# A change to a kernel

A Trainium2 kernel in Tile for eight cores. Each change is traced through the code before it is run; then its result is given, and at the end why.

## The inputs

From the reference program:

~~~python
D_MODEL = 2048
BATCH = 1
SEQ = 256
DEPTH = 1
CHUNK = 64
D_PLE = 256
FOX_HEAD_DIM = 64
FOX_WIDTH = D_MODEL // 2
FOX_HEADS = FOX_WIDTH // FOX_HEAD_DIM
Q_BLOCK = 128
SSD_HEAD_DIM = 64
SSD_WIDTH = D_MODEL // 2
SSD_HEADS = SSD_WIDTH // SSD_HEAD_DIM
SSD_GROUPS = 2
SSD_STATE = 128
SSD_CONV = 4
SSD_CONV_DIM = SSD_WIDTH + 2 * SSD_GROUPS * SSD_STATE
MIX_WIDTH = FOX_WIDTH + SSD_WIDTH
IN_SPLITS = [
    FOX_WIDTH,
    FOX_WIDTH,
    FOX_WIDTH,
    FOX_HEADS,
    SSD_WIDTH,
    SSD_GROUPS * SSD_STATE,
    SSD_GROUPS * SSD_STATE,
    SSD_WIDTH,
    SSD_HEADS,
]
IN_COLS = int(sum(IN_SPLITS))
D_FF = 5632
FFN_CONV = 3
EPS = 1e-6
kernel_name = "hybrid_fox_ssd_convffn_ple"
_drawn_inputs = setup_float32
def setup_float32(seed: int = 0) -> dict:
    key = jax.random.key(0)
    ks = jax.random.split(key, 24)
    f32 = jnp.float32
    def nrm(k, shape, scale):
        return jax.random.normal(k, shape, f32) * scale
    def gain(k, shape):
        return 1.0 + 0.05 * jax.random.normal(k, shape, f32)
    dt0 = jnp.exp(jax.random.uniform(ks[8], (DEPTH, SSD_HEADS), f32,
                                     np.log(1e-3).astype(np.float32), np.log(1e-1).astype(np.float32)))
    dt_bias = dt0 + jnp.log(-jnp.expm1(-dt0))
    return {
        "x": jax.random.normal(ks[0], (BATCH, SEQ, D_MODEL), f32),
        "p": jax.random.normal(ks[1], (DEPTH, BATCH, SEQ, D_PLE), f32),
        "mix_norm_w": gain(ks[2], (DEPTH, D_MODEL)),
        "w_in": nrm(ks[3], (DEPTH, D_MODEL, IN_COLS), D_MODEL ** -0.5),
        "fox_forget_bias": jax.random.uniform(ks[4], (DEPTH, FOX_HEADS), f32, 1.0, 4.0),
        "ssd_conv_w": nrm(ks[5], (DEPTH, SSD_CONV, SSD_CONV_DIM), SSD_CONV ** -0.5),
        "ssd_conv_b": nrm(ks[6], (DEPTH, SSD_CONV_DIM), 0.02),
        "ssd_dt_bias": dt_bias,
        "ssd_A_log": jnp.log(jax.random.uniform(ks[7], (DEPTH, SSD_HEADS), f32, 1.0, 16.0)),
        "ssd_D": gain(ks[9], (DEPTH, SSD_HEADS)),
        "ssd_norm_w": gain(ks[10], (DEPTH, SSD_WIDTH)),
        "w_out": nrm(ks[11], (DEPTH, MIX_WIDTH, D_MODEL), MIX_WIDTH ** -0.5),
        "ffn_norm_w": gain(ks[12], (DEPTH, D_MODEL)),
        "w_gate_up": nrm(ks[13], (DEPTH, D_MODEL, 2 * D_FF), D_MODEL ** -0.5),
        "ffn_conv_w": nrm(ks[14], (DEPTH, FFN_CONV, D_FF), FFN_CONV ** -0.5),
        "ffn_conv_b": nrm(ks[15], (DEPTH, D_FF), 0.02),
        "w_down": nrm(ks[16], (DEPTH, D_FF, D_MODEL), D_FF ** -0.5),
        "ple_norm_w": gain(ks[17], (DEPTH, D_MODEL)),
        "w_ple_gate": nrm(ks[18], (DEPTH, D_MODEL, D_MODEL), D_MODEL ** -0.5),
        "w_ple_proj": nrm(ks[19], (DEPTH, D_PLE, D_MODEL), D_PLE ** -0.5),
        "final_norm_w": gain(ks[20], (D_MODEL,)),
    }
def setup_float32(seed=0):
    import zlib
    import numpy as np
    out = dict(_drawn_inputs(seed))
    spreads = {}
    factors = {'ssd_conv_b': 3.428, 'ffn_conv_b': 6.964, 'ple_norm_w': 8.0}
    for name, (base, spread) in spreads.items():
        noise = np.random.default_rng([zlib.crc32(name.encode()), seed]).standard_normal(out[name].shape)
        drawn = base * np.exp(spread * noise) if base else spread * noise
        out[name] = __import__('jax').numpy.asarray(drawn.astype(out[name].dtype))
    for name, factor in factors.items():
        out[name] = (out[name] * factor).astype(out[name].dtype)
    return out
def setup_inputs():
    return {k: jnp.asarray(v).astype(jnp.bfloat16) for k, v in setup_float32(0).items()}
~~~

## The kernel

This version passes the check below. Parts that the changes do not touch are left out, as marked.

~~~python
from contextlib import ExitStack
from concourse import mybir
import concourse.bass as bass
ALU = mybir.AluOpType
AF = mybir.ActivationFunctionType
AX = mybir.AxisListType
AXES = ("core_a", "core_b", "hbm")
EPS = 1e-6
NEG = -1e30
DEPTH = 4
CS = (0, 128, 384)
def input_shard_spec():
    return {
        "fox_forget_bias": (None, AXES),
        "ssd_dt_bias": (None, AXES),
        "ssd_A_log": (None, AXES),
        "ssd_D": (None, AXES),
        "ssd_norm_w": (None, AXES),
        "w_out": (None, None, AXES),
        "ffn_norm_w": (None, AXES),
        "ffn_conv_w": (None, None, AXES),
        "ffn_conv_b": (None, AXES),
# ... lines 23 to 28 left out
class VF:
    def __init__(self, f):
        self.f = f
        self.b = f[:].bitcast(mybir.dt.bfloat16)
    def __getitem__(self, i):
        return self.b[i]
def kernel(tc, ins, outs):
    nc = tc.nc
    bf = mybir.dt.bfloat16
    f32 = mybir.dt.float32
    out = outs[0]
    V, S, G, T = nc.vector, nc.scalar, nc.gpsimd, nc.tensor
# ... lines 41 to 46 left out
    rot = (pid + 1) & 3
    src = pid // 2
    srcr = (src + 3) & 3
    groups = [list(range(8))]
    with tc.sbuf_pool(name="w", bufs=1) as W, tc.sbuf_pool(name="wk", bufs=2) as K2, \
            tc.sbuf_pool(name="wk1", bufs=1) as K1, \
            tc.psum_pool(name="mm", bufs=5) as PM, tc.psum_pool(name="mx", bufs=3) as PX, ExitStack() as es:
        ee = ExitStack()
        E = ee.enter_context(tc.sbuf_pool(name="early", bufs=1))
        win = ins["w_in"][0].rearrange("(k p) c -> p k c", p=128)
        xv = ins["x"][0].rearrange("(t p) d -> p t d", p=128)
        xt = E.tile([128, 2, 2048], bf, name="xt")
        nc.sync.dma_start(out=xt[:, 0, :], in_=xv[:, 0, :])
        pr = W.tile([18, 128], bf, name="pr")
        S.dma_start(out=pr[0:16, :], in_=ins["mix_norm_w"][0].rearrange("(a b) -> a b", b=128))
        wfd = E.tile([128, 2, 32], bf, name="wfd")
        xo = W.tile([128, 2, 256], bf, name="xo")
        def const(name, dt, base, fill, pattern, cm, op):
            c = W.tile([128, 128], dt, name=name)
            G.memset(c[:], base)
            G.affine_select(out=c[:], in_=c[:], pattern=pattern, compare_op=op, fill=fill, base=0,
                            channel_multiplier=cm)
            return c
        idb = const("idb", bf, 0.0, 1.0, [[-1, 128]], 1, ALU.not_equal)
        mhalf = W.tile([128, 1], f32, name="mhalf")
        G.memset(mhalf[:], -0.5)
        idf = const("idf", f32, 0.0, 1.0, [[-1, 128]], 1, ALU.not_equal)
        wrm = W.tile([128, 512], bf, name="wrm")
        V.memset(wrm[:], 0.0)
        cbz = W.tile([128, 512], bf, name="cbz")
        V.memset(cbz[:], 0.0)
        on_h = W.tile([128, 128], bf, name="on_h")
        V.memset(on_h[:], 0.5)
        hp = W.tile([128, 4, 2], bf, name="hp")
        cvr = E.tile([4, 512], bf, name="cvr")
        pr2 = W.tile([5, 128], bf, name="pr2")
# ... lines 83 to 85 left out
        fcr = E.tile([4, 768], bf, name="fcr")
        cw = ins["ssd_conv_w"][0]
        cb = ins["ssd_conv_b"]
        wi = [E.tile([128, 16, 256], bf, name="wi%d" % i) for i in range(3)]
        offs = (pid * 256 + 3088, pid * 256, rot * 256 + grp * (4624 - 2048) + 2048)
        chain = []
        def wload(out, in_):
            d = nc.sync.dma_start(out=out, in_=in_)
            if len(chain) >= DEPTH:
                tc.add_manual_dep(d.ins, chain[-DEPTH].ins.name,
                                  mybir.DependencyInfo(mybir.DependencyClass.Sync, mybir.DependencyReason.DATA), reason="prefetch depth")
            chain.append(d)
        def wi_load(i, a, b):
            wload(wi[i][:, a:b, :], win[:, a:b, bass.ds(offs[i], 256)])
        wi_load(0, 0, 8)
        nc.sync.dma_start(out=xt[:, 1, :], in_=xv[:, 1, :])
        nc.sync.dma_start(out=xo[:], in_=xv[:, :, bass.ds(pid * 256, 256)])
        nc.sync.dma_start(out=pr[16:18, :], in_=ins["mix_norm_w"][0, bass.ds(pid * 256, 256)].rearrange("(a b) -> a b", b=128))
        wrow = ins["w_in"][0, bass.ds(pid * 256, 256), :].rearrange("(k p) c -> p k c", p=128)
        nc.sync.dma_start(out=wfd[:, :, 0:16], in_=wrow[:, :, 3072:3088])
        nc.sync.dma_start(out=wfd[:, :, 16:32], in_=wrow[:, :, 5648:5664])
        wi_load(0, 8, 16)
        for a, m, o in ((0, 128, pid * 128), (128, 384, grp * 128 + 1024)):
            nc.sync.dma_start(out=cvr[:, a:a + m], in_=cw[:, bass.ds(o, m)])
        wi_load(1, 0, 8)
        for a, m, o in ((0, 128, pid * 128), (128, 384, grp * 128 + 1024)):
            nc.sync.dma_start(out=cbz[0:1, a:a + m], in_=cb[:, bass.ds(o, m)])
        for i, p in enumerate(("fox_forget_bias", "ssd_dt_bias", "ssd_A_log", "ssd_D")):
            nc.sync.dma_start(out=hp[:, i, :], in_=ins[p][0].partition_broadcast(128))
        wi_load(1, 8, 16)
        wi_load(2, 0, 8)
        wi_load(2, 8, 16)
        nc.sync.dma_start(out=fcr[0:3, 0:704], in_=ins["ffn_conv_w"][0])
        nc.sync.dma_start(out=fcr[3:4, 0:704], in_=ins["ffn_conv_b"][0:1, :])
        wo = W.tile([128, 16, 256], bf, name="wo")
# ... lines 121 to 123 left out
        wgu = W.tile([128, 16, 2, 704], bf, name="wgu")
        wguv = ins["w_gate_up"][0].rearrange("(k p) c -> p k c", p=128)
        for a, b in ((0, 384), (384, 704)):
            for g in range(2):
                for c in range(0, 16, 2):
                    wload(wgu[:, c:c + 2, g, a:b], wguv[:, c:c + 2, bass.ds(pid * 704 + (g * 5632 + a), b - a)])
        wd = W.tile([128, 8, 6, 256], bf, name="wd")
        V.memset(wd[64:128, :, 5, :], 0.0)
# ... lines 132 to 136 left out
        pt = W.tile([128, 2, 256], bf, name="pt")
        wload(pt[:], ins["p"][0, 0].rearrange("(t p) d -> p t d", p=128))
        wpp = W.tile([128, 2, 256], bf, name="wpp")
        wload(wpp[:], ins["w_ple_proj"][0].rearrange("(k p) c -> p k c", p=128))
        fnb = W.tile([128, 256], bf, name="fnb")
# ... lines 142 to 146 left out
        oc2 = W.tile([128, 1], bf, name="oc2")
        V.memset(oc2[:], 1.0 / 2048)
        oc4 = W.tile([128, 1], bf, name="oc4")
        V.memset(oc4[:], 4.0 / 2048)
        oc1 = W.tile([128, 1], bf, name="oc1")
        V.memset(oc1[:], 1.0 / 1024)
        uc = E.tile([128, 3, 259], bf, name="uc")
        V.memset(uc[:, :, 0:3], 0.0)
        gs = W.tile([128, 6, 258], bf, name="gs")
        V.memset(gs[:], 0.0)
        es.enter_context(tc.manual_schedule(engines={mybir.EngineType.PE, mybir.EngineType.DVE, mybir.EngineType.Activation,
                                             mybir.EngineType.Pool}))
        def warm(n):
            ps = PM.tile([128, 512], f32, name="pm")
            for i in range(n):
                T.matmul(ps[:], wrm[:, 0:128], wrm[:], start=True, stop=True)
        warm(7)
        prT = W.tile([128, 32], f32, name="prT")
        mixw, mixo, ffw, plw, sdw = prT[:, 0:16], prT[:, 16:18], prT[:, 18:20], prT[:, 20:22], prT[:, 22:23]
        def mix_cols():
            ps = PX.tile([128, 32], bf, name="px")
            T.transpose(ps[:, 0:16], pr[0:16, :], idb[0:16, 0:16])
            V.tensor_copy(prT[:, 0:16], ps[:, 0:16])
        def mixo_cols():
            ps = PX.tile([128, 32], bf, name="px")
            T.transpose(ps[:, 0:18], pr[:], idb[0:18, 0:18])
            V.tensor_copy(mixo, ps[:, 16:18])
        ssq = W.tile([128, 2], f32, name="ssq")
        rsc = W.tile([128, 2], f32, name="rsc")
        hT = E.tile([128, 16, 256], bf, name="hT")
        rsb = W.tile([128, 2, 128], f32, name="rsb")
        junk = E.tile([128, 2048], bf, name="junk")
        def xprep(t):
            tsl = slice(t * 128, t * 128 + 128)
            for g in range(4):
                ps = PM.tile([128, 4, 128], bf, name="pm")
                for k in range(4):
                    kk = 4 * g + k
                    T.transpose(ps[:, k, :], xt[:, t, kk * 128:(kk + 1) * 128], idb[:])
                V.tensor_tensor(out=hT[:, 4 * g:4 * g + 4, tsl], in0=ps[:],
                                in1=mixw[:, 4 * g:4 * g + 4].unsqueeze(2).to_broadcast([128, 4, 128]), op=ALU.mult)
            S.activation(junk[:], xt[:, t, :], AF.Square, accum_out=ssq[:, t:t + 1])
            V.tensor_scalar(ssq[:, t:t + 1], ssq[:, t:t + 1], 1.0 / 2048, EPS, ALU.mult, ALU.add)
            G.tensor_tensor(out=rsc[:, t:t + 1], in0=ssq[:, t:t + 1], in1=mhalf[:], op=ALU.pow)
        def xstat(t):
            ps = PX.tile([128, 128], f32, name="px")
            T.matmul(ps[:], rsc[:, t:t + 1].to_broadcast([128, 128]), idf[:], start=True, stop=True)
            S.copy(rsb[:, t, :], ps[:])
        def rs(t, n):
            return rsb[:, t, :].unsqueeze(1).to_broadcast([128, n, 128])
        z4 = W.tile([128, 2, 4], f32, name="z4")
        cat = W.tile([128, 2, 6], f32, name="cat")
        chl = W.tile([128, 2, 2, 6], bf, name="chl")
        sp, dA = cat[:, :, 0:4], cat[:, :, 4:6]
        e4 = W.tile([128, 2, 4], f32, name="e4")
        Ah = W.tile([128, 2], f32, name="Ah")
        hb = hp[:, 0:2, :].rearrange("p a b -> p (a b)")
        xoT = W.tile([128, 2, 256], bf, name="xoT")
        wfs = E.tile([128, 2, 32], bf, name="wfs")
        sF = E.tile([128, 8, 2, 4], f32, name="sF")
        rxF = E.tile([128, 8, 8], f32, name="rxF")
        z8 = W.tile([128, 2, 4], f32, name="z8")
        def alltoall(dst, src, stream):
            with tc.collective(replica_groups=groups, shared_outs=[dst], sems=1, stream=stream) as cc:
                (recv,) = cc.sems
                inc = cc.remote_dma_broadcast_einops(dst, src, remote_sem=recv, rearrange="R P S F -> S P R F")
                cc.wait_inc(recv, inc, acquire=[dst])
        def gates_mm():
            mixo_cols()
            ps = PX.tile([128, 2, 256], bf, name="px")
            for j in range(2):
                for t in range(2):
                    T.transpose(ps[:, j, t * 128:t * 128 + 128], xo[:, t, j * 128:j * 128 + 128], idb[:])
            S.copy(xoT[:], ps[:])
            V.tensor_tensor(out=wfs[:], in0=wfd[:], in1=mixo.unsqueeze(2).to_broadcast([128, 2, 32]), op=ALU.mult)
            pf = PX.tile([128, 2, 32], f32, name="px")
            for t in range(2):
                for j in range(2):
                    T.matmul(pf[:, t, :], xoT[:, j, t * 128:t * 128 + 128], wfs[:, j, :], start=(j == 0), stop=(j == 1))
            for c in (0, 2):
                V.tensor_copy(sF[:, :, :, c:c + 2].rearrange("p d t c -> p t d c"),
                              pf[:, :, 8 * c:8 * c + 16].rearrange("p t (d c) -> p t d c", c=2))
            alltoall(rxF[:], sF[:].rearrange("p d t c -> p d (t c)"), "f")
        def gates_a():
            V.tensor_reduce(z8[:].rearrange("p t c -> p (t c)"), rxF[:].rearrange("p r f -> p f r"), AX.X, ALU.add)
            for t in range(2):
                V.scalar_tensor_tensor(z4[:, t, :], z8[:, t, :], rsc[:, t:t + 1], hb, ALU.mult, ALU.add)
            V.tensor_scalar(z4[:, :, 0:2], z4[:, :, 0:2], -1.0, None, ALU.mult)
            V.scalar_tensor_tensor(e4[:], z4[:], -1.0, z4[:], ALU.mult, ALU.max)
            S.activation(e4[:], e4[:], AF.Exp, scale=-1.0)
            S.activation(Ah[:], hp[:, 2, :], AF.Exp)
            S.activation(e4[:], e4[:], AF.Ln, bias=1.0)
        def gates_b():
            V.scalar_tensor_tensor(sp, z4[:], 0.0, e4[:], ALU.max, ALU.add)
            for t in range(2):
                V.scalar_tensor_tensor(dA[:, t, :], sp[:, t, 2:4], -1.0, Ah[:], ALU.mult, ALU.mult)
            V.tensor_copy(chl[:, 0, :, :], cat[:])
            V.tensor_tensor(out=chl[:, 1, :, :], in0=cat[:], in1=chl[:, 0, :, :], op=ALU.subtract)
        def cum(dst, t, c, m, start, stop):
            for i in range(2):
                T.matmul(dst, chl[:, i, t, c:c + 1].to_broadcast([128, 128]), m[:], start=start and i == 0,
                         stop=stop and i == 1)
        cvc = W.tile([128, 3, 4], f32, name="cvc")
        cdg = E.tile([128, 3, 4, 128], bf, name="cdg")
        dcl = W.tile([128, 1], f32, name="dcl")
        ddg = E.tile([128, 128], bf, name="ddg")
        def ssd_params():
            ps = PX.tile([128, 32], bf, name="px")
            T.transpose(ps[:, 0:5], pr2[:], idb[0:5, 0:5])
            V.tensor_copy(prT[:, 18:23], ps[:, 0:5])
            ps = PX.tile([128, 3, 4], bf, name="px")
            for i in range(3):
                T.transpose(ps[:, i, :], cvr[:, CS[i]:CS[i] + 128], idb[0:4, 0:4])
            V.tensor_scalar(cvc[:], ps[:], 0.5, None, ALU.mult)
            for i in range(3):
                for k in range(4):
                    if k < 2:
                        S.activation(cdg[:, i, k, :], idb[:], AF.Copy, scale=cvc[:, i, k:k + 1])
                    else:
                        V.tensor_scalar(cdg[:, i, k, :], idb[:], cvc[:, i, k:k + 1], None, ALU.mult)
        def skip_diag():
            V.tensor_copy(dcl[0:64, :], hp[0:64, 3, 0:1])
            V.tensor_copy(dcl[64:128, :], hp[64:128, 3, 1:2])
            V.tensor_scalar(ddg[:], idb[:], dcl[:], None, ALU.mult)
        qT = E.tile([128, 2, 256], bf, name="qT")
        V.memset(qT[:], 0.0)
        kT = E.tile([128, 256], bf, name="kT")
        vn = E.tile([128, 2, 192], bf, name="vn")
        V.memset(vn[:, :, 64:128], 0.0)
        zT = E.tile([128, 256], bf, name="zT")
        vT = E.tile([128, 256], bf, name="vT")
        def ends(ap):
            return ap.rearrange("p (a b) -> p a b", a=3)[:, 0:3:2, :]
        sA = xt[:].rearrange("p t d -> p (t d)")[:, 0:3584].rearrange("p (s f) -> p s f", s=14)
        sB = junk[:].rearrange("p (s f) -> p s f", s=8)
        rxA = E.tile([128, 8, 256], bf, name="rxA")
        rxB = E.tile([128, 8, 256], bf, name="rxB")
        def rs2(n):
            return rsb[:].rearrange("p t f -> p (t f)").unsqueeze(1).to_broadcast([128, n, 256])
        pA = []
        def proj_a(t, ks):
            if not pA:
                pA.extend(PM.tile([128, 256], f32, name="pm") for e in range(2))
            for k in range(*ks):
                for e in range(2):
                    T.matmul(pA[e][:, t * 128:t * 128 + 128], wi[0][:, k, e * 128:e * 128 + 128],
                             hT[:, k, t * 128:t * 128 + 128], start=(k == 0), stop=(k == 15))
        def send_a():
            xc = E.tile([128, 2, 256], bf, name="xc")
            for e, o in ((0, slot_a), (1, slot_a1)):
                V.tensor_tensor(out=xc[:, e:e + 1, :], in0=pA[e][:].unsqueeze(1), in1=rs2(1), op=ALU.mult)
                V.tensor_copy(sA[:, bass.ds(o, 4), :], xc[:, e:e + 1, :].to_broadcast([128, 4, 256]))
            alltoall(rxA[:], sA[:, 0:8, :], "xa")
        def recv_a():
            V.tensor_copy(uc[:, 0:1, 3:259], rxA[:, bass.ds(src, 1), :])
            V.tensor_copy(uc[:, 1:3, 3:259], rxA[:, 4:6, :])
        def proj_b(i, hooks={}):
            n = 0
            for e in range(2):
                ps = PM.tile([128, 256], f32, name="pm")
                for k in range(16):
                    T.matmul(ps[:], wi[i][:, k, e * 128:e * 128 + 128], hT[:, k, :], start=(k == 0), stop=(k == 15))
                    n += 1
                    if n in hooks:
                        hooks[n]()
                V.tensor_tensor(out=sB[:, bass.ds((slot_b if i == 1 else rot * 2) + e, 1), :],
                                in0=ps[:].unsqueeze(1), in1=rs2(1), op=ALU.mult)
        def recv_b():
            for h in range(2):
                hs = slice(64 * h, 64 * h + 64)
                V.tensor_scalar(qT[hs, h:h + 1, :], rxB[hs, bass.ds(src, 1), :], 0.125, None, ALU.mult)
            V.tensor_copy(kT[:].unsqueeze(1), rxB[:, bass.ds(src + 4, 1), :])
            S.copy(zT[:].unsqueeze(1), rxB[:, bass.ds(srcr + 4, 1), :])
            S.copy(vT[:].unsqueeze(1), rxB[:, bass.ds(srcr, 1), :])
        def v_tok():
            ps = PX.tile([128, 2, 128], bf, name="px")
            for t in range(2):
                T.transpose(ps[:, t, :], vT[:, t * 128:t * 128 + 128], idb[:])
            for t in range(2):
                V.tensor_copy(ends(vn[:, t, :]), ps[:, t, :].rearrange("p (a b) -> p a b", a=2))
        xbc = E.tile([128, 3, 256], bf, name="xbc")
        xn = E.tile([128, 2, 192], bf, name="xn")
        V.memset(xn[:, :, 64:128], 0.0)
        pay = [VF(W.tile([128, 129], f32, name="pay%d" % t)) for t in range(2)]
        yev = [VF(W.tile([128, 8, 129], f32, name="yev%d" % t)) for t in range(2)]
        def bcol(ap):
            return ap.to_broadcast([128, 128])
        pes = {}
        def fox_s(t):
            nk = t + 1
            sc = PX.tile([128, 2, 256], f32, name="px")
            for h in range(2):
                T.matmul(sc[:, h, 0:128 * nk], qT[:, h, t * 128:t * 128 + 128], kT[:, 0:128 * nk], start=True, stop=False)
                cum(sc[:, h, t * 128:t * 128 + 128], t, h, tri, False, False)
                if t == 1:
                    cum(sc[:, h, 0:128], 0, h, nsg, False, False)
                T.matmul(sc[:, h, t * 128:t * 128 + 128], idb[:], mkq[:], start=False, stop=True)
            pes[t] = sc
        def fox_e(t):
            nk, sc = t + 1, pes[t]
            nm = K2.tile([128, 2], f32, name="nm")
            V.tensor_reduce(nm[:], sc[:, :, 0:128 * nk], AX.X, ALU.max, negate=True)
            pe = K2.tile([128, 2, 256], bf, name="pe")
            sm = K2.tile([128, 2], f32, name="sm")
            for h in range(2):
                S.activation(pe[:, h, 0:128 * nk], sc[:, h, 0:128 * nk], AF.Exp, bias=nm[:, h:h + 1],
                             accum_out=sm[:, h:h + 1])
            V.reciprocal(sm[:], sm[:])
            for h in range(2):
                V.tensor_scalar(pe[:, h, 0:128 * nk], pe[:, h, 0:128 * nk], sm[:, h:h + 1], None, ALU.mult)
            pes[t] = pe
        def fox_t(t):
            nk, pe = t + 1, pes[t]
            pT = PX.tile([128, 2, 2, 128], bf, name="px")
            for h in range(2):
                for b in range(nk):
                    T.transpose(pT[:, h, b, :], pe[:, h, b * 128:(b + 1) * 128], idb[:])
            pes[t] = pT
        def fox_v(t):
            nk, pT = t + 1, pes[t]
            pTs = K1.tile([128, 2, 2, 128], bf, name="pTs")
            V.tensor_copy(pTs[:, :, 0:nk, :], pT[:, :, 0:nk, :])
            yp = PX.tile([128, 128], f32, name="px")
            for h in range(2):
                for b in range(nk):
                    T.matmul(yp[:], vn[:, b, 64 * h:64 * h + 128], pTs[:, h, b, :], start=(h == 0 and b == 0),
                             stop=(h == 1 and b == nk - 1))
            S.copy(pay[t][:, 0:128], yp[:])
        def conv(t):
            tsl = slice(t * 128, t * 128 + 128)
            cv = PX.tile([128, 3, 128], f32, name="px")
            for i in range(3):
                for k in range(4):
                    T.matmul(cv[:, i, :], cdg[:, i, k, :], uc[:, i, t * 128 + k:t * 128 + k + 128], start=(k == 0), stop=False)
                T.matmul(cv[:, i, :], cbz[:, CS[i]:CS[i] + 128], on_h[:], start=False, stop=True)
            th = K2.tile([128, 3, 128], f32, name="th")
            S.activation(th[:], cv[:], AF.Tanh)
            V.scalar_tensor_tensor(xbc[:, :, tsl], th[:], 1.0, cv[:], ALU.add, ALU.mult)
        sst = ({}, {})
        def decay(t):
            ab = PX.tile([128, 4, 128], f32, name="px")
            for h in range(2):
                cum(ab[:, h, :], t, 4 + h, tri, True, False)
                T.matmul(ab[:, h, :], idb[:], mkl[:], start=False, stop=True)
                if t == 1:
                    cum(ab[:, 2 + h, :], t, 4 + h, tri, True, True)
            cl = PX.tile([128, 2, 2], f32, name="px")
            for i in range(2):
                T.matmul(cl[:, 0, :], tri[:], chl[:, i, t, 4:6], start=(i == 0), stop=(i == 1))
            if t == 1:
                for i in range(2):
                    T.matmul(cl[:, 1, :], nsg[:], chl[:, i, 0, 4:6], start=(i == 0), stop=(i == 1))
            na = K2.tile([128, 2, 2], f32, name="na")
            V.tensor_scalar(na[:, 0:t + 1, :], cl[:, 0:t + 1, :], -1.0, None, ALU.mult)
            de = K1.tile([128, 4, 128], f32, name="de")
            for h in range(2):
                S.activation(de[:, h, :], ab[:, h, :], AF.Exp, bias=na[:, 0, h:h + 1])
                if t == 1:
                    S.activation(de[:, 2 + h, :], ab[:, 2 + h, :], AF.Exp, bias=na[:, 1, h:h + 1])
            sst[t]['de'] = de
        def zgate(t):
            tsl = slice(t * 128, t * 128 + 128)
            tz = K2.tile([128, 128], f32, name="tz")
            S.activation(tz[:], zT[:, tsl], AF.Tanh, scale=0.5)
            V.scalar_tensor_tensor(tz[:], tz[:], 1.0, zT[:, tsl], ALU.add, ALU.mult)
            sst[t]['tz'] = tz
        def ssd_a(t):
            tsl = slice(t * 128, t * 128 + 128)
            de = sst[t]['de']
            gp = PX.tile([128, 2, 128], f32, name="px")
            T.matmul(gp[:, 0, :], xbc[:, 1, tsl], xbc[:, 2, tsl], start=True, stop=True)
            if t == 1:
                T.matmul(gp[:, 1, :], xbc[:, 1, 0:128], xbc[:, 2, tsl], start=True, stop=True)
            xp = PX.tile([128, 128], bf, name="px")
            T.transpose(xp[:], xbc[:, 0, tsl], idb[:])
            V.tensor_copy(ends(xn[:, t, :]), xp[:].rearrange("p (a b) -> p a b", a=2))
            wm = E.tile([128, 2 + 2 * t, 128], bf, name="wm%d" % t)
            for h in range(2):
                V.scalar_tensor_tensor(wm[:, h, :], de[:, h, :], sp[:, t, 2 + h:3 + h], gp[:, 0, :], ALU.mult, ALU.mult)
                if t == 1:
                    V.scalar_tensor_tensor(wm[:, 2 + h, :], de[:, 2 + h, :], sp[:, 0, 2 + h:3 + h], gp[:, 1, :],
                                           ALU.mult, ALU.mult)
            sst[t]['wm'] = wm
        def ssd_b(t):
            tsl = slice(t * 128, t * 128 + 128)
            tz, wm = sst[t]['tz'], sst[t]['wm']
            yp = PX.tile([128, 128], f32, name="px")
            T.matmul(yp[:], ddg[:], xbc[:, 0, tsl], start=True, stop=False)
            for h in range(2):
                hs = slice(64 * h, 64 * h + 128)
                if t == 1:
                    T.matmul(yp[:], xn[:, 0, hs], wm[:, 2 + h, :], start=False, stop=False)
                T.matmul(yp[:], xn[:, t, hs], wm[:, h, :], start=False, stop=(h == 1))
            yg = K2.tile([128, 128], f32, name="yg")
            V.scalar_tensor_tensor(yg[:], yp[:], 0.5, tz[:], ALU.mult, ALU.mult)
            sq = K2.tile([128, 128], bf, name="sqy")
            S.activation(sq[:], yg[:], AF.Square)
            V.tensor_scalar(pay[t][:, 128:256], yg[:], sdw, None, ALU.mult)
            sst[t]['sq'] = sq
        def ssd_c(t):
            ss = PX.tile([128, 1], f32, name="px")
            T.matmul(ss[:], sst[t]['sq'][:], oc1[:], start=True, stop=True)
            V.tensor_scalar(pay[t].f[:, 128:129], ss[:], EPS / 8, None, ALU.add)
        def gather(dst, src, t):
            with tc.collective(replica_groups=groups, shared_outs=[dst.f[:]], sems=1, stream="s%d" % t) as cc:
                (recv,) = cc.sems
                inc = cc.remote_dma_broadcast_einops(dst.f[:], src.f[:], remote_sem=recv, repeat="R p f -> S p R f")
                cc.wait_inc(recv, inc, acquire=[dst.f[:]])
        def fold(out, v):
            a = K2.tile([128, 4], f32, name="fa")
            G.tensor_tensor(out=a[:], in0=v[:, 0:4], in1=v[:, 4:8], op=ALU.add)
            b = K2.tile([128, 2], f32, name="fb")
            G.tensor_tensor(out=b[:], in0=a[:, 0:2], in1=a[:, 2:4], op=ALU.add)
            G.tensor_tensor(out=out, in0=b[:, 0:1], in1=b[:, 1:2], op=ALU.add)
        def rstd_col(ev, late=False):
            st = K2.tile([128, 1], f32, name="st")
            (V.tensor_reduce if late else fold)(st[:], ev.f[:, :, 128:129].rearrange("p r o -> p (r o)"),
                                                *((AX.X, ALU.add) if late else ()))
            G.tensor_tensor(out=st[:], in0=st[:], in1=mhalf[:], op=ALU.pow)
            return st
        def rstd_bc(st, name):
            ps = PX.tile([128, 128], f32, name="px")
            T.matmul(ps[:], bcol(st[:]), idf[:], start=True, stop=True)
            r = K2.tile([128, 128], f32, name=name)
            S.copy(r[:], ps[:])
            return r
        x1 = W.tile([128, 2, 256], f32, name="x1")
        hp1 = [VF(W.tile([128, 129], f32, name="hp1%d" % t)) for t in range(2)]
        def pay_a(dst, sq, x, w, j):
            V.tensor_scalar(dst, x, w[:, j:j + 1], None, ALU.mult)
            S.activation(sq, x, AF.Square)
        def pay_b(dst, sqs, col, scale=1.0):
            ss = PX.tile([128, 1], f32, name="px")
            for i, q in enumerate(sqs):
                T.matmul(ss[:], q, col, start=(i == 0), stop=(i == len(sqs) - 1))
            V.tensor_scalar(dst, ss[:], scale * EPS / 8, None, ALU.add)
        def out_proj(t, st):
            tsl = slice(t * 128, t * 128 + 128)
            sq = K2.tile([128, 2, 128], bf, name="sqx")
            for j in range(2):
                ps = PM.tile([128, 2, 128], f32, name="pm")
                js = slice(128 * j, 128 * j + 128)
                for k in range(8):
                    T.matmul(ps[:, 1, :], wo[:, 8 + k, js], yev[t][:, k, 128:256], start=(k == 0), stop=(k == 7))
                for k in range(8):
                    T.matmul(ps[:, 0, :], wo[:, k, js], yev[t][:, k, 0:128], start=(k == 0), stop=False)
                T.matmul(ps[:, 0, :], idb[:], xoT[:, j, tsl], start=False, stop=True)
                if j == 0:
                    r = rstd_bc(st, "rs1")
                tm = K2.tile([128, 128], f32, name="tm")
                V.tensor_tensor(out=tm[:], in0=ps[:, 1, :], in1=r[:], op=ALU.mult)
                V.tensor_tensor(out=x1[:, j, tsl], in0=ps[:, 0, :], in1=tm[:], op=ALU.add)
                pay_a(hp1[t][:, 128 * j:128 * j + 128], sq[:, j, :], x1[:, j, tsl], ffw, j)
            return lambda: pay_b(hp1[t].f[:, 128:129], [sq[:, 0, :], sq[:, 1, :]], oc2[:])
        fcc = W.tile([128, 6, 4], f32, name="fcc")
        def ffn_params():
            ps = PX.tile([128, 6, 4], bf, name="px")
            for i in range(6):
                n = 128 if i < 5 else 64
                T.transpose(ps[0:n, i, :], fcr[:, i * 128:i * 128 + n], idb[0:4, 0:4])
            V.tensor_scalar(fcc[:, 0:5, :], ps[:, 0:5, :], 0.5, None, ALU.mult)
            V.tensor_scalar(fcc[0:64, 5, :], ps[0:64, 5, :], 0.5, None, ALU.mult)
        def tail_weights():
            for g in range(2):
                V.tensor_copy(wtl[:, :, 64 * g:64 * g + 64], wgu[:, :, g, 640:704])
        def gate_up(t, g, hooks={}):
            def h(k):
                return hev[t][:, k // 2, (k % 2) * 128:(k % 2) * 128 + 128]
            gsl = slice(2 + t * 128, 130 + t * 128)
            tl = (3 * g, 3 * g + 1, 3 * g + 2)
            nu = 3 - g
            ps = PM.tile([128, 4, 128], f32, name="pm")
            for i, m in enumerate(tl):
                for k in range(16):
                    w = wgu[:, k, 0, m * 128:m * 128 + 128] if m < 5 else wtl[:, k, :]
                    T.matmul(ps[:, i, :], w, h(k), start=(k == 0), stop=(k == 15))
                if i in hooks:
                    hooks[i]()
            if g == 0:
                self_r[t] = rstd_bc(self_r[t], "rs2")
            r = self_r[t]
            def rb(n):
                return r[:].unsqueeze(1).to_broadcast([128, n, 128])
            up = K2.tile([128, 3, 128], bf, name="up")
            V.tensor_tensor(out=gs[:, tl[0]:tl[0] + nu, gsl], in0=ps[:, 0:nu, :], in1=rb(nu), op=ALU.mult)
            if g == 1:
                V.tensor_tensor(out=gs[0:64, 5, gsl], in0=ps[0:64, 2, :], in1=r[0:64, :], op=ALU.mult)
                V.tensor_tensor(out=up[0:64, 2, :], in0=ps[64:128, 2, :], in1=r[64:128, :], op=ALU.mult)
            pu = PM.tile([128, 4, 128], f32, name="pm")
            for i in range(nu):
                m = tl[i]
                for k in range(16):
                    T.matmul(pu[:, i, :], wgu[:, k, 1, m * 128:m * 128 + 128], h(k), start=(k == 0), stop=(k == 15))
            cv = K2.tile([128, 3, 128], f32, name="cvf")
            for i, m in enumerate(tl):
                n = 128 if m < 5 else 64
                o = t * 128
                S.activation(cv[0:n, i, :], gs[0:n, m, o + 2:o + 130], AF.Identity, bias=fcc[0:n, m, 3:4],
                             scale=fcc[0:n, m, 2:3])
                for k in (1, 0):
                    V.scalar_tensor_tensor(cv[0:n, i, :], gs[0:n, m, o + k:o + k + 128], fcc[0:n, m, k:k + 1],
                                           cv[0:n, i, :], ALU.mult, ALU.add)
            th = K2.tile([128, 3, 128], f32, name="thf")
            sl = K2.tile([128, 3, 128], bf, name="s1")
            for p, a, b in ([(128, 0, 3)] if g == 0 else [(128, 0, 2), (64, 2, 3)]):
                S.activation(th[0:p, a:b, :], cv[0:p, a:b, :], AF.Tanh)
                V.scalar_tensor_tensor(sl[0:p, a:b, :], th[0:p, a:b, :], 1.0, cv[0:p, a:b, :], ALU.add, ALU.mult)
            V.tensor_tensor(out=up[:, 0:nu, :], in0=pu[:, 0:nu, :], in1=rb(nu), op=ALU.mult)
            for p, a, b in ([(128, 0, 3)] if g == 0 else [(128, 0, 2), (64, 2, 3)]):
                V.tensor_tensor(out=act[t][0:p, g, a:b, :], in0=up[0:p, a:b, :], in1=sl[0:p, a:b, :], op=ALU.mult)
        self_r = {}
        def gather_act(t, g):
            with tc.collective(replica_groups=groups, shared_outs=[aev[t][g][:]], sems=1, stream="a%d" % g) as cc:
                (recv,) = cc.sems
                inc = cc.remote_dma_broadcast_einops(aev[t][g][:], act[t][:, g, :, :].rearrange("p i f -> p (i f)"),
                                                     remote_sem=recv, repeat="R p f -> S p R f")
                cc.wait_inc(recv, inc, acquire=[aev[t][g][:]])
        hp2 = VF(W.tile([128, 129], f32, name="hp2"))
        hpj = [VF(W.tile([128, 64 + j], f32, name="hpj%d" % j)) for j in range(2)]
        def down(t, j, hooks={}):
            tsl = slice(t * 128, t * 128 + 128)
            ps = PM.tile([128, 128], f32, name="pm")
# ... lines 569 to 578 left out
        def x2_tok(t):
            ps = PX.tile([128, 256], f32, name="px")
            for j in range(2):
                T.transpose(ps[:, j * 128:j * 128 + 128], x2[t][:, j, :], idf[:])
            S.copy(x2n[t][:], ps[:])
        pT = W.tile([128, 2, 256], bf, name="pT2")
        def ple_proj_a():
            ps = PX.tile([128, 2, 256], bf, name="px")
            for j in range(2):
                for t in range(2):
                    T.transpose(ps[:, j, t * 128:t * 128 + 128], pt[:, t, j * 128:j * 128 + 128], idb[:])
            V.tensor_copy(pT[:], ps[:])
        def ple_proj_b():
            for t in range(2):
                ps = PX.tile([128, 256], f32, name="px")
                for j in range(2):
                    T.matmul(ps[:], pT[:, j, t * 128:t * 128 + 128], wpp[:, j, :], start=(j == 0), stop=(j == 1))
                V.tensor_scalar(pjh[:, t, :], ps[:], 0.5, None, ALU.mult)
        pay4 = [VF(W.tile([128, 129], f32, name="pay4%d" % t)) for t in range(2)]
        def ple(t, hooks={}):
            ss = K2.tile([128, 2], f32, name="ss4")
            st = K2.tile([128, 1], f32, name="stp")
            sv = pev0.f[:, :, 128:129] if t == 0 else pevj[1].f[:, :, 64:65]
            V.tensor_reduce(st[:], sv.rearrange("p r o -> p (r o)"), AX.X, ALU.add)
            G.tensor_tensor(out=st[:], in0=st[:], in1=mhalf[:], op=ALU.pow)
            pc = [PM.tile([128, 128], f32, name="pm") for c in range(2)]
# ... lines 605 to 614 left out
            th = K1.tile([128, 256], f32, name="thp")
            x3 = K1.tile([128, 256], f32, name="x3")
            sq = K2.tile([128, 256], bf, name="sq4")
            cs = [slice(0, 128), slice(128, 256)]
            for c in range(2):
                S.activation(th[:, cs[c]], pc[c][:], AF.Tanh, scale=st[:])
            for c in range(2):
                V.scalar_tensor_tensor(th[:, cs[c]], th[:, cs[c]], 1.0, pjh[:, t, cs[c]], ALU.add, ALU.mult)
                V.tensor_tensor(out=x3[:, cs[c]], in0=th[:, cs[c]], in1=x2n[t][:, cs[c]], op=ALU.add)
                S.activation(sq[:, cs[c]], x3[:, cs[c]], AF.Square, accum_out=ss[:, c:c + 1])
            V.tensor_scalar(ss[:, 0:1], ss[:, 0:1], 1.0 / 2048, EPS / 8, ALU.mult, ALU.add)
            V.tensor_tensor(out=pay4[t][:, 0:256], in0=x3[:], in1=fnb[:], op=ALU.mult)
            V.tensor_scalar(pay4[t].f[:, 128:129], ss[:, 1:2], 1.0 / 2048, ss[:, 0:1], ALU.mult, ALU.add)
        def final(t):
            st = rstd_col(oev[t], late=True)
            ov = out[0].rearrange("(t p) (r d) -> p t r d", p=128, r=8)
            V.tensor_scalar(oev[t][:, 0:4, 0:256], oev[t][:, 0:4, 0:256], st[:], None, ALU.mult)
            S.activation(oev[t][:, 4:6, 0:256], oev[t][:, 4:6, 0:256], AF.Copy, scale=st[:])
            V.tensor_scalar(oev[t][:, 6:8, 0:256], oev[t][:, 6:8, 0:256], st[:], None, ALU.mult)
            nc.sync.dma_start(out=ov[:, t, 0:4, :], in_=oev[t][:, 0:4, 0:256])
            nc.sync.dma_start(out=ov[:, t, 4:8, :], in_=oev[t][:, 4:8, 0:256])
        hev = [VF(W.tile([128, 8, 129], f32, name="hev0"))]
        mix_cols()
        xprep(0)
        warm(3)
        proj_a(0, (0, 8))
        xprep(1)
        xstat(0)
        proj_a(0, (8, 16))
        gates_mm()
        proj_a(1, (0, 16))
        xstat(1)
        send_a()
        ssd_params()
        proj_b(1, {20: lambda: (gates_a(), skip_diag())})
        proj_b(2, {8: gates_b, 16: lambda: decay(0)})
        alltoall(rxB[:], sB, "xb")
        recv_a()
        conv(0)
        decay(1)
        ssd_a(0)
        conv(1)
        warm(4)
        recv_b()
        fox_s(0)
        fox_e(0)
        v_tok()
        zgate(0)
        ssd_b(0)
        fox_s(1)
        ssd_c(0)
        fox_t(0)
        fox_v(0)
        gather(yev[0], pay[0], 0)
        fox_e(1)
        ssd_a(1)
        zgate(1)
        fox_t(1)
        ssd_b(1)
        fox_v(1)
        ssd_c(1)
        ffn_params()
        gather(yev[1], pay[1], 1)
        warm(8)
        out_proj(0, rstd_col(yev[0]))()
        gather(hev[0], hp1[0], 0)
        out_proj(1, rstd_col(yev[1]))()
        self_r[0] = rstd_col(hev[0])
        ee.close()
        L = es.enter_context(tc.sbuf_pool(name="late", bufs=1, reuse_waits="tile"))
        hev.append(VF(L.tile([128, 8, 129], f32, name="hev1")))
        act = [L.tile([128, 2, 3, 128], bf, name="act%d" % t) for t in range(2)]
        for t in range(2):
            G.memset(act[t][64:128, 1, 2, :], 0.0)
        aev = [[L.tile([128, 8, 384], bf, name="aev%d%d" % (t, g)) for g in range(2)] for t in range(2)]
        x2 = [L.tile([128, 2, 128], f32, name="x2%d" % t) for t in range(2)]
        sq2 = L.tile([128, 2, 2, 128], bf, name="sq2")
        x2n = [L.tile([128, 256], f32, name="x2n%d" % t) for t in range(2)]
        pev0 = yev[0]
        pevj = [VF(L.tile([128, 8, 64 + j], f32, name="pevj%d" % j)) for j in range(2)]
        oev = hev
        pjh = L.tile([128, 2, 256], f32, name="pjh")
        wtl = L.tile([128, 16, 128], bf, name="wtl")
        wpg = L.tile([128, 16, 256], bf, name="wpg")
        wpgv = ins["w_ple_gate"][0].rearrange("(k p) c -> p k c", p=128)
        for h in range(8):
            wload(wpg[:, 2 * h:2 * h + 2, :], wpgv[:, 2 * h:2 * h + 2, :])
        gather(hev[1], hp1[1], 1)
        gate_up(0, 0)
        gather_act(0, 0)
        tail_weights()
        gate_up(0, 1)
        self_r[1] = rstd_col(hev[1])
        gather_act(0, 1)
        gate_up(1, 0)
# ... lines 710 to 717 left out
        pay_a(hp2[:, 128:256], sq2[:, 0, 1, :], x2[0][:, 1, :], plw, 1)
        down(1, 0, {16: lambda: pay_b(hp2.f[:, 128:129], [sq2[:, 0, 0, :], sq2[:, 0, 1, :]], oc4[:], 4.0),
                    32: lambda: x2_tok(0)})
        gather(pev0, hp2, 0)
        pay_a(hpj[0][:, 0:128], sq2[:, 1, 0, :], x2[1][:, 0, :], plw, 0)
        gather(pevj[0], hpj[0], 1)
        down(1, 1)
        pay_a(hpj[1][:, 0:128], sq2[:, 1, 1, :], x2[1][:, 1, :], plw, 1)
        ple(0, {8: lambda: pay_b(hpj[1].f[:, 64:65], [sq2[:, 1, 0, :], sq2[:, 1, 1, :]], oc4[:], 4.0)})
        gather(pevj[1], hpj[1], 2)
        x2_tok(1)
# ... lines 729 to 734 left out
~~~

## The check

Each version is built for the chip and then run in the instruction-level simulator with its race detector on. The run must end, and the outputs must be finite and agree with the reference within bounds. A version can fail by a data race, a semaphore race, a deadlock, NaN or inf, wrong values, a read of memory that it has not written, or a refusal by the build. The simulator fills memory that was never written with NaN and refuses most reads of bytes that still belong to an earlier tile. Tile gives a tile its slot at its first write; tiles of one tag take their slots in the order in which the code first writes them, while other ready work may be reordered; a deadlock over slots is found when the kernel is built.

## Change 1, to the kernel above

~~~diff
--- before.py
+++ after.py
@@ -50,7 +50,7 @@
     groups = [list(range(8))]
     with tc.sbuf_pool(name="w", bufs=1) as W, tc.sbuf_pool(name="wk", bufs=2) as K2, \
             tc.sbuf_pool(name="wk1", bufs=1) as K1, \
-            tc.psum_pool(name="mm", bufs=5) as PM, tc.psum_pool(name="mx", bufs=3) as PX, ExitStack() as es:
+            tc.psum_pool(name="mm", bufs=4) as PM, tc.psum_pool(name="mx", bufs=4) as PX, ExitStack() as es:
         ee = ExitStack()
         E = ee.enter_context(tc.sbuf_pool(name="early", bufs=1))
         win = ins["w_in"][0].rearrange("(k p) c -> p k c", p=128)
@@ -99,12 +99,12 @@
             wload(wi[i][:, a:b, :], win[:, a:b, bass.ds(offs[i], 256)])
         wi_load(0, 0, 8)
         nc.sync.dma_start(out=xt[:, 1, :], in_=xv[:, 1, :])
+        wi_load(0, 8, 16)
         nc.sync.dma_start(out=xo[:], in_=xv[:, :, bass.ds(pid * 256, 256)])
         nc.sync.dma_start(out=pr[16:18, :], in_=ins["mix_norm_w"][0, bass.ds(pid * 256, 256)].rearrange("(a b) -> a b", b=128))
         wrow = ins["w_in"][0, bass.ds(pid * 256, 256), :].rearrange("(k p) c -> p k c", p=128)
         nc.sync.dma_start(out=wfd[:, :, 0:16], in_=wrow[:, :, 3072:3088])
         nc.sync.dma_start(out=wfd[:, :, 16:32], in_=wrow[:, :, 5648:5664])
-        wi_load(0, 8, 16)
         for a, m, o in ((0, 128, pid * 128), (128, 384, grp * 128 + 1024)):
             nc.sync.dma_start(out=cvr[:, a:a + m], in_=cw[:, bass.ds(o, m)])
         wi_load(1, 0, 8)
@@ -211,7 +211,7 @@
                 (recv,) = cc.sems
                 inc = cc.remote_dma_broadcast_einops(dst, src, remote_sem=recv, rearrange="R P S F -> S P R F")
                 cc.wait_inc(recv, inc, acquire=[dst])
-        def gates_mm():
+        def gates_t():
             mixo_cols()
             ps = PX.tile([128, 2, 256], bf, name="px")
             for j in range(2):
@@ -219,6 +219,7 @@
                     T.transpose(ps[:, j, t * 128:t * 128 + 128], xo[:, t, j * 128:j * 128 + 128], idb[:])
             S.copy(xoT[:], ps[:])
             V.tensor_tensor(out=wfs[:], in0=wfd[:], in1=mixo.unsqueeze(2).to_broadcast([128, 2, 32]), op=ALU.mult)
+        def gates_mm():
             pf = PX.tile([128, 2, 32], f32, name="px")
             for t in range(2):
                 for j in range(2):
@@ -270,11 +271,8 @@
             V.tensor_scalar(ddg[:], idb[:], dcl[:], None, ALU.mult)
         qT = E.tile([128, 2, 256], bf, name="qT")
         V.memset(qT[:], 0.0)
-        kT = E.tile([128, 256], bf, name="kT")
         vn = E.tile([128, 2, 192], bf, name="vn")
         V.memset(vn[:, :, 64:128], 0.0)
-        zT = E.tile([128, 256], bf, name="zT")
-        vT = E.tile([128, 256], bf, name="vT")
         def ends(ap):
             return ap.rearrange("p (a b) -> p a b", a=3)[:, 0:3:2, :]
         sA = xt[:].rearrange("p t d -> p (t d)")[:, 0:3584].rearrange("p (s f) -> p s f", s=14)
@@ -315,15 +313,11 @@
             for h in range(2):
                 hs = slice(64 * h, 64 * h + 64)
                 V.tensor_scalar(qT[hs, h:h + 1, :], rxB[hs, bass.ds(src, 1), :], 0.125, None, ALU.mult)
-            V.tensor_copy(kT[:].unsqueeze(1), rxB[:, bass.ds(src + 4, 1), :])
-            S.copy(zT[:].unsqueeze(1), rxB[:, bass.ds(srcr + 4, 1), :])
-            S.copy(vT[:].unsqueeze(1), rxB[:, bass.ds(srcr, 1), :])
         def v_tok():
             ps = PX.tile([128, 2, 128], bf, name="px")
             for t in range(2):
-                T.transpose(ps[:, t, :], vT[:, t * 128:t * 128 + 128], idb[:])
-            for t in range(2):
-                V.tensor_copy(ends(vn[:, t, :]), ps[:, t, :].rearrange("p (a b) -> p a b", a=2))
+                T.transpose(ps[:, t:t + 1, :], rxB[:, bass.ds(srcr, 1), t * 128:t * 128 + 128], idb[:])
+            return lambda: [V.tensor_copy(ends(vn[:, t, :]), ps[:, t, :].rearrange("p (a b) -> p a b", a=2)) for t in range(2)]
         xbc = E.tile([128, 3, 256], bf, name="xbc")
         xn = E.tile([128, 2, 192], bf, name="xn")
         V.memset(xn[:, :, 64:128], 0.0)
@@ -336,7 +330,7 @@
             nk = t + 1
             sc = PX.tile([128, 2, 256], f32, name="px")
             for h in range(2):
-                T.matmul(sc[:, h, 0:128 * nk], qT[:, h, t * 128:t * 128 + 128], kT[:, 0:128 * nk], start=True, stop=False)
+                T.matmul(sc[:, h:h + 1, 0:128 * nk], qT[:, h, t * 128:t * 128 + 128], rxB[:, bass.ds(src + 4, 1), 0:128 * nk], start=True, stop=False)
                 cum(sc[:, h, t * 128:t * 128 + 128], t, h, tri, False, False)
                 if t == 1:
                     cum(sc[:, h, 0:128], 0, h, nsg, False, False)
@@ -351,6 +345,9 @@
             for h in range(2):
                 S.activation(pe[:, h, 0:128 * nk], sc[:, h, 0:128 * nk], AF.Exp, bias=nm[:, h:h + 1],
                              accum_out=sm[:, h:h + 1])
+            pes[t] = (pe, sm)
+        def fox_n(t):
+            nk, (pe, sm) = t + 1, pes[t]
             V.reciprocal(sm[:], sm[:])
             for h in range(2):
                 V.tensor_scalar(pe[:, h, 0:128 * nk], pe[:, h, 0:128 * nk], sm[:, h:h + 1], None, ALU.mult)
@@ -398,21 +395,20 @@
                     T.matmul(cl[:, 1, :], nsg[:], chl[:, i, 0, 4:6], start=(i == 0), stop=(i == 1))
             na = K2.tile([128, 2, 2], f32, name="na")
             V.tensor_scalar(na[:, 0:t + 1, :], cl[:, 0:t + 1, :], -1.0, None, ALU.mult)
-            de = K1.tile([128, 4, 128], f32, name="de")
+            de = E.tile([128, 2 + 2 * t, 128], f32, name="de%d" % t)
             for h in range(2):
                 S.activation(de[:, h, :], ab[:, h, :], AF.Exp, bias=na[:, 0, h:h + 1])
                 if t == 1:
                     S.activation(de[:, 2 + h, :], ab[:, 2 + h, :], AF.Exp, bias=na[:, 1, h:h + 1])
             sst[t]['de'] = de
-        def zgate(t):
+        tz = E.tile([128, 256], f32, name="tz")
+        def zgate_a():
+            S.activation(tz[:].unsqueeze(1), rxB[:, bass.ds(srcr + 4, 1), :], AF.Tanh, scale=0.5)
+        def zgate_b(t):
             tsl = slice(t * 128, t * 128 + 128)
-            tz = K2.tile([128, 128], f32, name="tz")
-            S.activation(tz[:], zT[:, tsl], AF.Tanh, scale=0.5)
-            V.scalar_tensor_tensor(tz[:], tz[:], 1.0, zT[:, tsl], ALU.add, ALU.mult)
-            sst[t]['tz'] = tz
+            V.scalar_tensor_tensor(tz[:, tsl].unsqueeze(1), tz[:, tsl].unsqueeze(1), 1.0, rxB[:, bass.ds(srcr + 4, 1), tsl], ALU.add, ALU.mult)
         def ssd_a(t):
             tsl = slice(t * 128, t * 128 + 128)
-            de = sst[t]['de']
             gp = PX.tile([128, 2, 128], f32, name="px")
             T.matmul(gp[:, 0, :], xbc[:, 1, tsl], xbc[:, 2, tsl], start=True, stop=True)
             if t == 1:
@@ -420,6 +416,9 @@
             xp = PX.tile([128, 128], bf, name="px")
             T.transpose(xp[:], xbc[:, 0, tsl], idb[:])
             V.tensor_copy(ends(xn[:, t, :]), xp[:].rearrange("p (a b) -> p a b", a=2))
+            sst[t]['gp'] = gp
+        def ssd_w(t):
+            de, gp = sst[t]['de'], sst[t]['gp']
             wm = E.tile([128, 2 + 2 * t, 128], bf, name="wm%d" % t)
             for h in range(2):
                 V.scalar_tensor_tensor(wm[:, h, :], de[:, h, :], sp[:, t, 2 + h:3 + h], gp[:, 0, :], ALU.mult, ALU.mult)
@@ -429,7 +428,7 @@
             sst[t]['wm'] = wm
         def ssd_b(t):
             tsl = slice(t * 128, t * 128 + 128)
-            tz, wm = sst[t]['tz'], sst[t]['wm']
+            wm = sst[t]['wm']
             yp = PX.tile([128, 128], f32, name="px")
             T.matmul(yp[:], ddg[:], xbc[:, 0, tsl], start=True, stop=False)
             for h in range(2):
@@ -437,8 +436,11 @@
                 if t == 1:
                     T.matmul(yp[:], xn[:, 0, hs], wm[:, 2 + h, :], start=False, stop=False)
                 T.matmul(yp[:], xn[:, t, hs], wm[:, h, :], start=False, stop=(h == 1))
+            sst[t]['yp'] = yp
+        def ssd_y(t):
+            yp = sst[t]['yp']
             yg = K2.tile([128, 128], f32, name="yg")
-            V.scalar_tensor_tensor(yg[:], yp[:], 0.5, tz[:], ALU.mult, ALU.mult)
+            V.scalar_tensor_tensor(yg[:], yp[:], 0.5, tz[:, t * 128:t * 128 + 128], ALU.mult, ALU.mult)
             sq = K2.tile([128, 128], bf, name="sqy")
             S.activation(sq[:], yg[:], AF.Square)
             V.tensor_scalar(pay[t][:, 128:256], yg[:], sdw, None, ALU.mult)
@@ -641,45 +643,55 @@
         xprep(1)
         xstat(0)
         proj_a(0, (8, 16))
+        gates_t()
+        proj_a(1, (0, 8))
+        xstat(1)
+        proj_a(1, (8, 16))
         gates_mm()
-        proj_a(1, (0, 16))
-        xstat(1)
         send_a()
         ssd_params()
-        proj_b(1, {20: lambda: (gates_a(), skip_diag())})
-        proj_b(2, {8: gates_b, 16: lambda: decay(0)})
+        proj_b(1, {24: gates_a})
+        proj_b(2, {8: lambda: (skip_diag(), recv_a()), 20: gates_b, 28: lambda: decay(0)})
         alltoall(rxB[:], sB, "xb")
-        recv_a()
         conv(0)
         decay(1)
+        conv(1)
         ssd_a(0)
-        conv(1)
-        warm(4)
+        ssd_w(0)
+        ssd_a(1)
+        warm(2)
+        ssd_b(0)
         recv_b()
         fox_s(0)
+        zgate_a()
+        vc = v_tok()
         fox_e(0)
-        v_tok()
-        zgate(0)
-        ssd_b(0)
+        zgate_b(0)
+        ssd_y(0)
+        vc()
+        fox_n(0)
         fox_s(1)
+        fox_t(0)
         ssd_c(0)
-        fox_t(0)
         fox_v(0)
         gather(yev[0], pay[0], 0)
         fox_e(1)
-        ssd_a(1)
-        zgate(1)
+        ssd_w(1)
+        ssd_b(1)
+        zgate_b(1)
+        ssd_y(1)
+        fox_n(1)
         fox_t(1)
-        ssd_b(1)
+        ssd_c(1)
         fox_v(1)
-        ssd_c(1)
         ffn_params()
+        warm(2)
+        st0 = rstd_col(yev[0])
         gather(yev[1], pay[1], 1)
-        warm(8)
-        out_proj(0, rstd_col(yev[0]))()
+        fin0 = out_proj(0, st0)
+        fin0()
         gather(hev[0], hp1[0], 0)
         out_proj(1, rstd_col(yev[1]))()
-        self_r[0] = rstd_col(hev[0])
         ee.close()
         L = es.enter_context(tc.sbuf_pool(name="late", bufs=1, reuse_waits="tile"))
         hev.append(VF(L.tile([128, 8, 129], f32, name="hev1")))
@@ -700,6 +712,7 @@
         for h in range(8):
             wload(wpg[:, 2 * h:2 * h + 2, :], wpgv[:, 2 * h:2 * h + 2, :])
         gather(hev[1], hp1[1], 1)
+        self_r[0] = rstd_col(hev[0])
         gate_up(0, 0)
         gather_act(0, 0)
         tail_weights()
~~~

### Trace

1. The hunks, in the diff's order.
 - Pools: "mm" 5→4 banks, "mx" 3→4; the total stays 8.
 - `wi_load(0, 8, 16)` moves ahead of the `xo`, `pr`, `wfd` loads.
 - `gates_mm` splits into `gates_t` and `gates_mm`.
 - Tiles `kT`, `zT`, `vT` and their copies go; `v_tok`, `fox_s` and the z gate read `rxB` at `srcr`, `src + 4`, `srcr + 4`. `v_tok` returns its two copies as a lambda.
 - `fox_e` splits off `fox_n`; `pes[t]` briefly holds a pair.
 - `de` moves from K1 to E as `de0`, `de1`; `tz` becomes one E tile [128, 256].
 - `ssd_a` splits off `ssd_w`, `ssd_b` splits off `ssd_y`; `gp` and `yp` travel in `sst`.
 - The schedule is reordered; `st0` and `self_r[0]` move.

2. Load order. Does the prefetch chain change? The `wload` sequence is still wi0a, wi0b, wi1a, wi1b, wi2a, ...; the fifth, wi2a, waits on wi0a as before. The moved load only passes plain loads, none of which it depends on. Closed.

3. `gates_t`/`gates_mm`. `xoT` and `wfs` are kernel-level tiles, written in `gates_t` by `S.copy(xoT[:], ps[:])` and the V multiply, and read by the `pf` matmuls later in code order. `proj_a(1, ...)` between them does not write either. In `proj_a(1, (0, 8))` then `(8, 16)`, `start=(k == 0)` falls once per e, after t=0 finished at k=15. The Trainium skill's PSUM page says a `first_mm` clears the bits of the whole bank, not data; t=0's sums are already final, so they stay. `xstat(1)` writes a px bank, so the open pm groups keep their bits.

4. "pm" with 4 slots. `pA` holds 2 from `proj_a(0, (0, 8))` to `send_a`. Meanwhile `xprep(1)` needs four tiles one after the other, each read by its own V multiply: 2 free slots rotate. `proj_b` uses one at a time after `send_a`. `gate_up` holds `ps` and `pu`, 2; `out_proj` makes two in turn; `ple` makes 2. Parts of `down` and `ple` and lines 710-717 are left out, so any further tiles there are not counted. The printed part peaks at 3.

5. "px" with 4 slots: does a live tile block a first write that precedes its release? The four engines follow the written order. Count after each call:
 - `decay(1)`: ab, cl, both read inside; 0 left. `conv(1)`: 0 left.
 - `ssd_a(0)`: gp0 stays, xp goes; `ssd_w(0)` frees gp0: 0.
 - `ssd_a(1)`: gp1 stays, xp is copied and freed: 1. `warm(2)` is pm.
 - `ssd_b(0)`: yp0: 2. `fox_s(0)`: sc0: 3. `v_tok()`: 4, full.
 - `fox_e(0)` frees sc0: 3. `ssd_y(0)` frees yp0: 2. `vc()` frees the transposes: 1.
 - `fox_s(1)`: 2. `fox_t(0)`: pT 3. `ssd_c(0)`: ss is the fourth, freed at once: 3. `fox_v(0)` frees pT by its copy, then yp: 3, freed: 2.
 - `fox_e(1)` frees sc1, `ssd_w(1)` frees gp1: 0. `ssd_b(1)`, `fox_t(1)`, `ssd_c(1)`, `fox_v(1)` use at most 2.
 With three banks `v_tok` would have hung; the pool edit to 4 is exactly what is needed. No cycle.

6. Hooks. `n` counts 1 to 32. `gates_a` at 24 of `proj_b(1)` reads `rxF`, sent in `gates_mm`. In `proj_b(2)`: `skip_diag` and `recv_a` at 8, `gates_b` at 20, `decay(0)` at 28. `chl` is written at 20 and read at 28. `decay(0)` puts matmuls on PE inside an open pm group but into px banks. Can `recv_a` on V wait for ever on `rxA`, since V's drains of `proj_b(2)` stand behind it? Every core sends "xa" in `send_a`, before `proj_b(1)`, and that send does not depend on `proj_b(2)`. Closed by `alltoall(rxA[:], sA[:, 0:8, :], "xa")`.

7. Direct reads of `rxB`. Indices: `src = pid // 2` is 0 to 3, so `src + 4` is at most 7; `srcr` is masked to 0..3, `srcr + 4` at most 7. The tile has 8 slots, in bounds. The mapping matches the removed copies: k at `src + 4`, z at `srcr + 4`, v at `srcr`. `cc.wait_inc(recv, inc, acquire=[dst])` makes `rxB` an acquired output, and Tile tracks PE and ACT reads of it as it did the V and S copies. Nothing writes `rxB` afterwards.

8. Are the operands legal on PE? The moving operand is SBUF bf16 [128, 1, 128·nk], partition in dim 0, unit step; the output `sc[:, h:h + 1, ...]` has the same shape and at most 256 fp32 columns. `v_tok` gives a bf16 transpose from [128, 1, 128] to [128, 1, 128], contiguous and of even length. A register-held start is new among the printed PE operands. The lines defining `pid` are left out, so whether its value is available on PE is not shown; this remains a residual risk, not a finding.

9. z gate. `zgate_a` writes all 256 columns of `tz`; `zgate_b(0)` changes 0:128 in place, `ssd_y(0)` reads 0:128; `zgate_b(1)` does 128:256 before `ssd_y(1)`. Half (1 + tanh(z/2))·z is formed as before: the 0.5 is in `yg`. Is the order right? `zgate_a` stands after `recv_b` and before both uses. Yes.

10. fox and ssd state. `fox_e` leaves `(pe, sm)`, `fox_n` unpacks it and its retained last line sets `pes[t] = pe` before `fox_t`. For t=0: e, n, t, v; for t=1: s, e, n, t, v. `vc()` fills both halves of `vn` before `fox_v(0)`. `ssd_a(0)` and `ssd_a(1)` follow `conv(0)` and `conv(1)`; `ssd_b(1)` reads `xn[:, 0]`, `xn[:, 1]` and `wm1`, all earlier. `ddg` comes from `skip_diag`, before `ssd_b(0)`. `ssd_c` reads `sq`, set in `ssd_y`, which precedes it each time.

11. Space. E gains de0 1024, de1 2048, tz 1024 bytes and loses 3·512; K1 loses 2048 and K2 2·512. Net −512 bytes per partition.

12. The tail. `st0` is computed before the "s1" gather: Pool waits for `yev[0]`, which every core already sent, so no cross-core cycle. K2 "st" has 2 slots: st0, the `yev[1]` column, then `hev[0]`'s, which takes st0's slot after `rstd_bc` in `out_proj(0)`; `hev[1]`'s takes the second after `out_proj(1)`. `self_r[0]` is set before `gate_up(0, 0)` uses it. The moved fold reads `hev[0]`, a W tile, so `ee.close()` does not touch it. All uses of `tz`, `de`, `rxB` precede `ee.close()`.

13. Weighing. No step ends in a fault. The tightest place is "px" at `v_tok`, with gp1, yp0, sc0 and the transposes filling 4 of 4, closed by `bufs=4` and by `fox_e(0)` freeing sc0 before `fox_s(1)`. The riskiest new access is PE reading `rxB[:, bass.ds(src + 4, 1), ...]`; its bytes are ordered by `cc.wait_inc(recv, inc, acquire=[dst])`. A build refusal of that operand is the main alternative. The forecast is a pass.

Verdict before the run: it passes the check (chance of passing: 84 in 100).

### Result

The version passed the check.

## Why change 1 passed

A near version deadlocked:

~~~text
concourse.bass_interp.DeadlockException: Deadlock detected!
Tile de_654 (needed by I-655, InstActivation from kernel.py::400) is waiting for a slot of tag 'de' (without tag= or offset=, a tile's tag is its name) of pool 'wk1' (bufs=1); all of that tag's slots are held by de_604.
If the tiles on a line above must be live at the same time, raise bufs= for their tag or give some of them another tag.
Core 0, ins I-656, InstActivation from kernel.py::402 deadlocked waiting for instruction I-655, InstActivation from kernel.py::400 to start in instruction I-656
[cut]
~~~

From that version to this one:

~~~diff
--- before.py
+++ after.py
@@ -396,5 +396,5 @@
             na = K2.tile([128, 2, 2], f32, name="na")
             V.tensor_scalar(na[:, 0:t + 1, :], cl[:, 0:t + 1, :], -1.0, None, ALU.mult)
-            de = K1.tile([128, 4, 128], f32, name="de")
+            de = E.tile([128, 2 + 2 * t, 128], f32, name="de%d" % t)
             for h in range(2):
                 S.activation(de[:, h, :], ab[:, h, :], AF.Exp, bias=na[:, 0, h:h + 1])
~~~

The place that could break is `de`. `decay(1)` still comes before `conv(1)`, but the reads of the first `de` moved into `ssd_w(0)`, written after `conv(1)`. With one slot in `wk1`, the first `S.activation(de[:, h, :], ...)` of `decay(1)` waits until `ssd_w(0)` has read the first `de`. Those reads are on Vector, behind `conv(1)`'s `V.scalar_tensor_tensor(xbc[:, :, tsl], th[:], ...)`. That one needs `S.activation(th[:], cv[:], AF.Tanh)`, which stands behind the waiting exponential on the Activation queue: a cycle.

The near version's message names the slot end of it: de_654, needed by I-655, an InstActivation, waits while de_604 holds the only slot, and I-656 waits for I-655. The Vector leg follows from the code's order; the message does not name it.

`de = E.tile([128, 2 + 2 * t, 128], f32, name="de%d" % t)` gives each t its own tag and slot, so the wait is gone. The rule comes from the message: all slots of one tag held by a live tile.

The earlier passing kernel also used the single slot with `decay(1)` before `ssd_a(0)`. There the wm reads stood in `ssd_a(0)`, ahead of `conv(1)`, so Vector could release the slot.

On a chip. No chip run of this version is shown, and a pass in the simulator leaves that open.

The trace in hindsight. The outcome was right, but the real risk was not traced: step 11 treats `de` as bytes only and step 1 merely lists its move, so no step closes the slot wait.
Step 5, "With three banks `v_tok` would have hung", is false: there `fox_e(0)` could free sc0, so it would only stall. Three px banks would hang at `ssd_c(0)` instead (not run): gp1, sc1 and pT hold all three, and every release needs a Vector read that stands behind `ssd_c(0)`'s own (sc1's Activation reads wait for `nm`, which Vector makes).
Step 4, "peaks at 3", is false as occupancy: pA's 2 plus two rotating `xprep(1)` tiles can fill 4.
Step 13, "the tightest place is "px" at `v_tok`", is false: `ssd_c(0)` also fills 4 of 4.
Step 8's doubt, resting on left-out `pid` lines, is settled for build and simulator. Step 4 also left `down` and the unprinted parts of `ple` uncounted.

To carry over. When a reordering moves the last reads of a single-slot tile behind another engine-crossing stage, follow the slot wait along each in-order engine queue, for SBUF tags as well as PSUM ones.
